# A change to a kernel

A Trainium2 kernel in Tile. Each change is traced through the code before it is run; then its result is given, and at the end why.

## The inputs

From the reference program:

~~~python
D_MODEL = 1024
BATCH = 1
SEQ = 256
DEPTH = 2
HEAD_DIM = 64
A_Q_HEADS = 8
A_KV_HEADS = 2
WINDOW = 128
B_HEADS = 8
WIN_ROWS = 8
WIN_COLS = 16
QCOLS = 16
KCOLS = QCOLS + WIN_COLS
C_Q_HEADS = 8
C_KV_HEADS = 2
A_Q = A_Q_HEADS * HEAD_DIM
A_KV = A_KV_HEADS * HEAD_DIM
B_W = B_HEADS * HEAD_DIM
C_Q = C_Q_HEADS * HEAD_DIM
C_KV = C_KV_HEADS * HEAD_DIM
BRANCH_WIDTH = A_Q
N_BRANCH = 3
IN_SIZES = (A_Q, A_KV, A_KV, B_W, B_W, B_W, C_Q, C_KV, C_KV, N_BRANCH * D_MODEL)
N_IN = A_Q + 2 * A_KV + 3 * B_W + C_Q + 2 * C_KV + N_BRANCH * D_MODEL
D_FF = 2816
META = 16
BLOCK = 128
PAD_FRONT = BLOCK - META
GRID_W = 64
ROPE_THETA = 10000.0
EPS = 1e-6
NEG = -1e30
kernel_name = "hybrid_gated_window_neighbourhood_axial_encoder"
_drawn_inputs = setup_inputs
def setup_inputs(seed: int = 0) -> dict:
    key = jax.random.key(seed)
    ks = jax.random.split(key, 17)
    f32 = jnp.float32
    def nrm(k, shape, scale):
        return jax.random.normal(k, shape, f32) * scale
    def gain(k, shape):
        return 1.0 + 0.02 * jax.random.normal(k, shape, f32)
    return {
        "x": nrm(ks[0], (BATCH, SEQ, D_MODEL), 1.0),
        "meta_tokens": nrm(ks[1], (META, D_MODEL), 1.0),
        "ffn1_norm": gain(ks[2], (DEPTH, D_MODEL)),
        "ffn1_w_in": nrm(ks[3], (DEPTH, D_MODEL, 2 * D_FF), D_MODEL ** -0.5),
        "ffn1_w_out": nrm(ks[4], (DEPTH, D_FF, D_MODEL), D_FF ** -0.5),
        "mix_norm": gain(ks[5], (DEPTH, D_MODEL)),
        "w_in": nrm(ks[6], (DEPTH, D_MODEL, N_IN), D_MODEL ** -0.5),
        "sink_a": nrm(ks[7], (DEPTH, A_Q_HEADS), 0.5),
        "rpb_b": nrm(ks[8], (DEPTH, B_HEADS, 2 * WIN_ROWS - 1, 2 * WIN_COLS - 1), 0.1),
        "qnorm_c": gain(ks[9], (DEPTH, HEAD_DIM)),
        "knorm_c": gain(ks[10], (DEPTH, HEAD_DIM)),
        "w_branch": nrm(ks[11], (DEPTH, N_BRANCH, BRANCH_WIDTH, D_MODEL), BRANCH_WIDTH ** -0.5),
        "w_out": nrm(ks[12], (DEPTH, D_MODEL, D_MODEL), D_MODEL ** -0.5),
        "ffn2_norm": gain(ks[13], (DEPTH, D_MODEL)),
        "ffn2_w_in": nrm(ks[14], (DEPTH, D_MODEL, 2 * D_FF), D_MODEL ** -0.5),
        "ffn2_w_out": nrm(ks[15], (DEPTH, D_FF, D_MODEL), D_FF ** -0.5),
        "final_norm": gain(ks[16], (D_MODEL,)),
    }
def setup_inputs(seed=0):
    import zlib
    import numpy as np
    out = dict(_drawn_inputs(seed))
    spreads = {}
    factors = {'ffn1_norm': 4.481,
     'mix_norm': 8.0,
     'sink_a': 8.0,
     'rpb_b': 4.945,
     'qnorm_c': 8.0,
     'knorm_c': 8.0,
     'ffn2_norm': 4.929,
     'final_norm': 2.86}
    for name, (base, spread) in spreads.items():
        noise = np.random.default_rng([zlib.crc32(name.encode()), seed]).standard_normal(out[name].shape)
        drawn = base * np.exp(spread * noise) if base else spread * noise
        out[name] = __import__('jax').numpy.asarray(drawn.astype(out[name].dtype))
    for name, factor in factors.items():
        out[name] = (out[name] * factor).astype(out[name].dtype)
    return out
~~~

## The kernel

This version passes the check below. Parts that the changes do not touch are left out, as marked.

~~~python
import math
from contextlib import ExitStack
import numpy as np
import concourse.bass as bass
import concourse.tile as tile
from concourse import mybir
from concourse._compat import with_exitstack
F32 = mybir.dt.float32
F32R = mybir.dt.float32r
AF = mybir.ActivationFunctionType
ALU = mybir.AluOpType
AX = mybir.AxisListType.X
PSUM = bass.MemoryType.PSUM
D = 1024
DFF = 2816
DEPTH = 2
META = 16
GRID = 256
T = GRID + META
ROWS, COLS = 4, 64
HD = 64
EPS = 1e-6
NEG = -1e30
A_Q, A_KV = 0, 512
B_Q, B_K, B_V = 768, 1280, 1792
C_Q, C_KV = 2304, 2816
GATES = 3072
def _constants():
# ... lines 29 to 35 left out
    def angles(position, freq_index, dim):
        inv = (10000.0 ** (-(np.arange(0, dim, 2) / dim))).astype(np.float32)
        return (position[None, :].astype(np.float32) * inv[freq_index][:, None]).astype(np.float32)
# ... lines 39 to 46 left out
    def window(qpos):
        ok = (np.abs(qpos[:, None] - pos[None, :]) <= 128) | ~grid[None, :]
        return np.where(ok, 0.0, NEG)
    mask_a = [window(pos[i * 128:(i + 1) * 128]) for i in range(2)]
    mask_am = window(np.tile(pos[GRID:], 8))
    mask_b = []
    for i in range(2):
        qc = 32 * i + 31 - p // ROWS
        kc = np.tile(24 * i + np.arange(40), ROWS)
        start = np.clip(qc - 8, 0, COLS - 16)
        ok = (kc[None, :] >= start[:, None]) & (kc[None, :] < start[:, None] + 16)
        mask_b.append(np.concatenate([np.where(ok, 0.0, NEG), np.zeros((128, META))], axis=1))
# ... lines 59 to 71 left out
def encoder_kernel(ctx: ExitStack, tc: tile.TileContext, x, meta_tokens, ffn1_norm, ffn1_w_in, ffn1_w_out,
# ... lines 73 to 75 left out
    PE, ACT, DVE, POOL = nc.tensor, nc.scalar, nc.vector, nc.gpsimd
    _, where = _constants()
    NCONST = consts.shape[1]
    RAW, SPLIT, PTS = 4, 4, 4
    const = ctx.enter_context(tc.tile_pool(name="const", bufs=1))
    big = ctx.enter_context(tc.tile_pool(name="big", bufs=1))
    wts = ctx.enter_context(tc.tile_pool(name="wts", bufs=2))
    sb = ctx.enter_context(tc.tile_pool(name="sb", bufs=2))
    ps = ctx.enter_context(tc.tile_pool(name="ps", bufs=1, space=PSUM))
    counter = [0]
    def nm(s):
        counter[0] += 1
        return f"{s}{counter[0]}"
    def scr():
        return sb.tile([128, 2, T], F32, name=nm("scr"), tag="scr", bufs=5)
    def acc_tile():
        return ps.tile([128, 2, 512], F32, name=nm("acc"), tag="acc", bufs=2)
    def bank(tag, bufs=1):
        return ps.tile([128, 512], F32, name=nm(tag), tag=tag, bufs=bufs)
    def bc(ap, n):
        return ap[:, None, :].to_broadcast([ap.shape[0], n, ap.shape[1]])
    flip_copy = [0]
    def late_dma(dst, src):
        tc.keep_in_program_order(nc.sync.dma_start(dst, src))
    def evac(dst, src):
        flip_copy[0] ^= 1
        if flip_copy[0]:
            ACT.copy(dst, src)
        else:
            DVE.tensor_copy(dst, src)
    cst = const.tile([128, NCONST], F32, name="cst")
    n_id = where["ident"][1]
    ACT.dma_start(cst[:, :n_id], consts[:, :n_id])
    def C(name):
        a, b = where[name]
        return cst[:, a:b]
    ident, heads = C("ident"), C("heads")
    ones = const.tile([128, 128], F32, name="ones")
    POOL.memset(ones, 1.0)
    h = big.tile([128, 8, T], F32, name="h")
    def wide():
        return sb.tile([128, 4, T], F32, name=nm("p"), tag="p", bufs=3)
    def qk(*shape, dt=F32):
        n = math.prod(shape)
        t = sb.tile([128, 1408], dt, name=nm("qk"), tag="qk", bufs=6)[:, :n]
        names = " ".join("abcd"[:len(shape)])
        return t.rearrange(f"p ({names}) -> p {names}", **dict(zip("abcd", shape)))
    norm1 = sb.tile([128, 128], F32, name="norm1", tag="dg", bufs=2)[:16]
    ACT.dma_start(norm1, ffn1_norm.rearrange("l (k p) -> (l k) p", p=128))
    pt = bank("s", 3)
    for _ in range(10):
# ... lines 127 to 130 left out
    for half in range(2):
# ... lines 132 to 135 left out
    gcol = const.tile([128, 60], F32, name="gcol")
# ... lines 137 to 142 left out
    def load_pair(j):
        pt = bank("s", 3)
        for i in range(2):
            for k in range(2):
                c0 = (2 * j + k) * 128
                PE.transpose(pt[:, (2 * i + k) * 128:(2 * i + k + 1) * 128], x_nat[i][:, c0:c0 + 128], ident)
        hv = h[:, 2 * j:2 * j + 2, :GRID].rearrange("p k (c r) -> p k r c", r=ROWS)
        pv = pt.rearrange("p (i k r c) -> p i k r c", i=2, k=2, r=2)
        ACT.copy(hv[:, :, 0:2, :], pv[:, 0])
        DVE.tensor_copy(hv[:, :, 2:4, :], pv[:, 1])
    gshuf = const.tile([128, 4], F32, name="gshuf")
    swap16 = [(i + 16) % 32 for i in range(32)]
    sink = const.tile([128, DEPTH, 8], F32, name="sink")
    in_mixer = [False]
    unit_no = [0]
    def lo_engine():
        unit_no[0] += 1
        return POOL if in_mixer[0] and unit_no[0] % 3 == 0 else DVE
    def unit(nk, loads, pairs=False):
        n = nk * 256
        raw = wts.tile([128, 1024], F32, name=nm("raw"), tag="raw", bufs=RAW)
        hi = wts.tile([128, 1024], F32R, name=nm("hi"), tag="hi", bufs=SPLIT)
        lo = wts.tile([128, 1024], F32R, name=nm("lo"), tag="lo", bufs=SPLIT)
        for dst, src in loads:
# ... lines 167 to 178 left out
    def plain(w, r0, nk, c0):
        units = []
        while nk:
            n = min(nk, 4)
            units.append(unit(n, [(lambda t, n=n: t.rearrange("p (k c) -> p k c", k=n),
                                   w[r0:r0 + n * 128, c0:c0 + 256].rearrange("(k p) c -> p k c", p=128))]))
            r0 += n * 128
            nk -= n
        return units
    def head_pairs(w, c0, half):
        units = []
        for r0 in (0, 512):
            loads = []
            for g in range(2):
                src = w[r0:r0 + 512, c0 + g * 256 + half * 128:c0 + g * 256 + half * 128 + 128]
                loads.append((lambda t, g=g: t.rearrange("p (k g c) -> p k g c", k=4, g=2)[:, :, g, :],
                              src.rearrange("(k p) c -> p k c", p=128)))
            units.append(unit(4, loads, pairs=True))
        return units
    def branch_rows(w, c0, paired):
        if not paired:
            return plain(w, 0, 4, c0)
        src = w[:, c0:c0 + 256].rearrange("(g t p) c -> g p t c", g=2, t=4)
        return [unit(4, [(lambda t, g=g: t[g * HD:(g + 1) * HD].rearrange("p (k c) -> p k c", k=4), src[g])
                         for g in range(2)])]
    def mm(acc, units, xh, xl, xk, n):
        rows = [(hi, lo, kk) for hi, lo in units for kk in range(hi.shape[1])]
        for k, (hi, lo, kk) in enumerate(rows):
            if isinstance(xh, list):
                rh, rl = xh[k // 4][:, k % 4, :n], xl[k // 4][:, k % 4, :n]
            else:
                rh, rl = xh[:, xk + k, :n], xl[:, xk + k, :n]
            for m in range(2):
                o = acc[:, m, :n]
                a, b = hi[:, kk, m * 128:(m + 1) * 128], lo[:, kk, m * 128:(m + 1) * 128]
                PE.matmul(o, a, rh, start=k == 0, stop=False)
                PE.matmul(o, a, rl, start=False, stop=False)
                PE.matmul(o, b, rh, start=False, stop=k == len(rows) - 1)
    def residual(mp, units, xh, xl, n, nxt):
        a = acc_tile()
        mm(a, units, xh, xl, 0, n)
        hv = h[:, 2 * mp:2 * mp + 2, :n]
        DVE.scalar_tensor_tensor(hv, a[:, :, :n], 0.5, hv, op0=ALU.mult, op1=ALU.add)
        if nxt is not None:
            nxt.pair(mp, n)
    def split(hi, lo, src):
        ACT.copy(hi, src)
        DVE.tensor_tensor(lo, src, hi.bitcast(F32), op=ALU.subtract)
    def rsqrt(dst, v, tmp):
        ACT.activation(dst, v, AF.Sqrt)
        DVE.reciprocal(dst, dst)
        DVE.tensor_tensor(tmp, dst, dst, op=ALU.mult)
        DVE.tensor_tensor(tmp, tmp, v, op=ALU.mult)
        DVE.tensor_scalar(tmp, tmp, -0.5, 1.5, op0=ALU.mult, op1=ALU.add)
        DVE.tensor_tensor(dst, dst, tmp, op=ALU.mult)
    class Norm:
        def __init__(self, g0):
            self.g0 = g0
            self.xh = big.tile([128, 8, T], F32R, name=nm("xh"), tag="xh")
            self.xl = big.tile([128, 8, T], F32R, name=nm("xl"), tag="xl")
            self.ss = big.tile([128, 2, T], F32, name=nm("ss"), tag="ss")
# ... lines 240 to 253 left out
        def finish(self, n):
            pt = bank("s", 3)
            for i in range(2):
                PE.matmul(pt[:, :n], ones, self.ss[:, i, :n], start=i == 0, stop=i == 1)
            r = big.tile([128, T], F32, name=nm("rstd"), tag="rstd", bufs=1)
            t = scr()
            DVE.tensor_scalar(t[:, 0, :n], pt[:, :n], 1.0 / D, EPS, op0=ALU.mult, op1=ALU.add)
            rsqrt(r[:, :n], t[:, 0, :n], t[:, 1, :n])
            return r
    def other_gains():
        grows = sb.tile([128, 128], F32, name="grows", tag="dg", bufs=2)[:44]
        for i, g in enumerate((mix_norm, ffn2_norm)):
            late_dma(grows[16 * i:16 * i + 16], g.rearrange("l (k p) -> (l k) p", p=128))
        late_dma(grows[32:40], final_norm.rearrange("(k p) -> k p", p=128))
        for i, g in enumerate((qnorm_c, knorm_c)):
            late_dma(grows[40 + 2 * i:42 + 2 * i].rearrange("l (r d) -> l r d", r=2),
                     g[:, None, :].to_broadcast([DEPTH, 2, HD]))
        pt = bank("pv")
        PE.transpose(pt[:, :44], grows, ident[:44, :44])
        DVE.tensor_copy(gcol[:, 16:], pt[:, :44])
        DVE.stream_shuffle(gshuf, gcol[:, 56:60], swap16)
    def ffn(w1, w2, norm, nxt, n, first=None):
        r = rb = None
        for half, (k0, nk) in enumerate(((0, 12), (12, 10))):
            hh = big.tile([128, 12, T], F32R, name=nm("hh"), tag="hh")
            hl = big.tile([128, 12, T], F32R, name=nm("hl"), tag="hl")
            for j in range(nk // 2):
# ... lines 281 to 286 left out
                mm(ua, plain(w1, 0, 8, DFF + (k0 + 2 * j) * 128), norm.xh, norm.xl, 0, n)
                g = scr()[:, :, :n]
                gate, up = ga[:, :, :n], ua[:, :, :n]
                if half == 0 and j == 0:
                    u = scr()[:, :, :n]
                    ACT.copy(g, gate)
                    ACT.copy(u, up)
                    gate, up = g, u
                DVE.tensor_tensor(g, gate, rb, op=ALU.mult)
# ... lines 296 to 298 left out
                split(hh[:, 2 * j:2 * j + 2, :n], hl[:, 2 * j:2 * j + 2, :n], g)
            if first and not half:
                other_gains()
            for mp in range(4):
                residual(mp, plain(w2, k0 * 128, nk, mp * 256), hh, hl, n, nxt if half else None)
    def small(shape=(128, 8)):
        return sb.tile(list(shape), F32, name=nm("sm"), tag="sm", bufs=14)
    def scores(p, i, s, den, mx, add, start, scale):
        n = s.shape[1]
        if scale is None:
            DVE.tensor_tensor_reduce(p[:, i, :n], s, add, -0.125, start, op0=ALU.add, op1=ALU.min,
                                     accum_out=mx[:, i:i + 1])
            ACT.activation(p[:, i, :n], p[:, i, :n], AF.Exp, bias=mx[:, i:i + 1], scale=-1.0,
                           accum_out=den[:, i:i + 1])
        else:
            DVE.tensor_reduce(mx[:, i:i + 1], s, axis=AX, op=ALU.max)
            DVE.tensor_scalar(mx[:, i:i + 1], mx[:, i:i + 1], scale, -1.0, op0=ALU.mult, op1=ALU.mult)
            ACT.activation(p[:, i, :n], s, AF.Exp, bias=mx[:, i:i + 1], scale=scale, accum_out=den[:, i:i + 1])
    def add_sinks(den, mx, sinks, n):
        e = small()
        DVE.tensor_tensor(e[:, :n], sinks, mx[:, :n], op=ALU.add)
        ACT.activation(e[:, :n], e[:, :n], AF.Exp)
        DVE.tensor_tensor(den[:, :n], den[:, :n], e[:, :n], op=ALU.add)
    def normalise(p, den):
        n = p.shape[1]
        DVE.reciprocal(den[:, :n], den[:, :n])
        DVE.tensor_tensor(p, p, den[:, :n, None].to_broadcast([128, n, p.shape[2]]), op=ALU.mult)
    def backwards(ap, blocks):
        return bass.AP(tensor=ap.tensor, offset=ap.offset + 127, ap=[list(ap.ap[0]), [128, blocks], [-1, 128]])
    def weighted(pv, vm, pmt, both, of_tile):
        for t in range(4 if vm is not None else 0):
            PE.matmul(pv[:, t * 128:(t + 1) * 128], vm[:, t * 128:(t + 1) * 128], pmt, start=t == 0, stop=False)
        for t, pts in enumerate(both):
            for kt in range(2):
                for g in range(2):
                    a, b = of_tile(t, g, kt, pts)
                    PE.matmul(pv[g * HD:(g + 1) * HD, t * 128:(t + 1) * 128], a, b,
                              start=vm is None and kt == 0, stop=kt == 1 and (vm is None or t == 3))
    def spread_meta(dst, src):
        DVE.tensor_tensor(dst, src, C("head_of")[:, :, None].to_broadcast([128, 8, HD]), op=ALU.mult)
    def v_prep(vt, meta_queries):
        vrep = sb.tile([128, 8, META], F32, name=nm("vrep"), tag="vrep", bufs=1)
        DVE.tensor_copy(vrep, vt[:, None, GRID:].to_broadcast([128, 8, META]))
        pt = bank("s", 3)
        for i in range(2):
            PE.transpose(pt[:, i * 128:(i + 1) * 128], vt[:, i * 128:(i + 1) * 128], ident)
        PE.transpose(pt[:, 256:384], vrep.rearrange("p a b -> p (a b)"), ident)
        v01 = sb.tile([128, 2, 128], F32, name=nm("v01"), tag="v01", bufs=2)
        DVE.tensor_copy(v01, pt[:, :256].rearrange("p (a b) -> p a b", a=2))
        vm = sb.tile([128, 8, HD], F32, name=nm("vm"), tag="vm", bufs=2)
        vv = pt[:, 256:384].rearrange("p (g d) -> p g d", g=2)
        for t in range(4):
            DVE.tensor_tensor(vm[:, 2 * t:2 * t + 2, :], vv,
                              C("head_of")[:, 2 * t:2 * t + 2, None].to_broadcast([128, 2, HD]), op=ALU.mult)
        v16 = None
        if meta_queries:
            PE.transpose(pt[:META, 384:512], vt[:, GRID:], ident)
            v16 = sb.tile([META, 128], F32, name=nm("v16"), tag="v16", bufs=1)
            DVE.tensor_copy(v16, pt[:META, 384:512])
        return v01, vm.rearrange("p h d -> p (h d)"), v16
    def grouped(br, q, kk, vt, oh, ol, masks, mask_m, sinks, sink_m, rq, meta_queries):
        v01, vm, v16 = v_prep(vt, meta_queries)
        if rq is None:
            nsink = small()
            DVE.tensor_scalar(nsink, sinks, -1.0, None, op0=ALU.mult)
        def products(qi, half, pm):
            p, mx, den = wide(), small(), small()
            for i in range(4):
                t, g = 2 * half + i // 2, i % 2
                s = bank("s", 3)[:, :T]
                PE.matmul(s, q[g * HD:(g + 1) * HD, t, qi * 128:(qi + 1) * 128], kk[g * HD:(g + 1) * HD, :],
                          start=True, stop=True)
                if rq is None:
                    scores(p, i, s, den, mx, masks[qi], nsink[:, 4 * g + t:4 * g + t + 1], None)
                else:
                    c = qi * 8 + 2 * t + g
                    scores(p, i, s, den, mx, None, None, rq[:, c:c + 1])
            if rq is None:
                e = small()
                DVE.tensor_copy(e[:, :4].rearrange("p (t g) -> p t g", g=2),
                                sinks.rearrange("p (g t) -> p t g", g=2)[:, 2 * half:2 * half + 2, :])
                add_sinks(den, mx, e[:, :4], 4)
            normalise(p[:, :, :GRID], den)
            DVE.tensor_tensor(pm[:, 4 * half:4 * half + 4], p[:, :, GRID:],
                              den[:, :4, None].to_broadcast([128, 4, META]), op=ALU.mult)
            return p
        def turned(p):
            both = []
            for t2 in range(2):
                pt = bank("s", 3)
                for g in range(2):
                    for kt in range(2):
                        PE.transpose(pt[:, (2 * g + kt) * 128:(2 * g + kt + 1) * 128],
                                     p[:, 2 * t2 + g, kt * 128:(kt + 1) * 128], ident)
                pts = sb.tile([128, 512], F32, name=nm("pts"), tag="pts", bufs=PTS)
                ACT.copy(pts, pt)
                both.append(pts)
            return both
        def values(qi, pm, both):
            pmt = sb.tile([128, 128], F32, name=nm("pmt"), tag="pmt", bufs=2)
            pt = bank("s", 3)
            PE.transpose(pt[:, :128], pm.rearrange("p a b -> p (a b)"), ident)
            DVE.tensor_copy(pmt, pt[:, :128])
            pv = bank("pv")
            weighted(pv, vm, pmt, both, lambda t, g, kt, pts: (
                v01[:, kt, g * HD:(g + 1) * HD], pts[:, (2 * g + kt) * 128:(2 * g + kt + 1) * 128]))
            sl = (slice(None), slice(4 * br, 4 * br + 4), slice(qi * 128, (qi + 1) * 128))
            split(oh[sl], ol[sl], pv.rearrange("p (t q) -> p t q", t=4))
        def meta_products():
            qm = sb.tile([128, 4, META], F32, name=nm("qm"), tag="qm", bufs=1)
            DVE.tensor_copy(qm, q[:, :, GRID:])
            qm = qm.rearrange("p t j -> p (t j)")
            s = bank("s", 3)[:, :T]
            for g in range(2):
                PE.matmul(s[g * HD:(g + 1) * HD, :], qm[g * HD:(g + 1) * HD, :], kk[g * HD:(g + 1) * HD, :],
                          start=True, stop=True)
            p = sb.tile([128, 1, T], F32, name=nm("pq"), tag="pq", bufs=1)
            den, mx = small(), small()
            nsm = None
            if rq is None:
                nsm = small()[:, :1]
                DVE.tensor_scalar(nsm, sink_m, -1.0, None, op0=ALU.mult)
            scores(p, 0, s, den, mx, mask_m, nsm, None if rq is None else rq[:, 16:17])
            if rq is None:
                add_sinks(den, mx, sink_m, 1)
            normalise(p[:, 0:1, :], den)
            return p
        last = None
        for qi in range(2):
            pm = sb.tile([128, 8, META], F32, name=nm("pm"), tag="pm", bufs=2)
            done = []
            for half in range(2):
                p = products(qi, half, pm)
                if last is not None:
                    last()
                yield
                last = lambda p=p, qi=qi, half=half, pm=pm, done=done: (
                    done.extend(turned(p)), values(qi, pm, done) if half else None)
        if meta_queries:
            p = meta_products()
        last()
        if not meta_queries:
            return
        yield
        pt = bank("s", 3)
        for kt in range(2):
            PE.transpose(pt[:, kt * 128:(kt + 1) * 128], p[:, 0, kt * 128:(kt + 1) * 128], ident)
        PE.transpose(pt[:META, 256:384], p[:, 0, GRID:], ident)
        pts = sb.tile([128, 512], F32, name=nm("pts"), tag="pts", bufs=PTS)
        evac(pts[:, :256], pt[:, :256])
        evac(pts[:META, 256:384], pt[:META, 256:384])
        pv = bank("pv")
        for g in range(2):
            o = pv[g * HD:(g + 1) * HD, :HD]
            for kt in range(2):
                PE.matmul(o, v01[:, kt, g * HD:(g + 1) * HD], pts[:, kt * 128 + g * HD:kt * 128 + (g + 1) * HD],
                          start=kt == 0, stop=False)
            PE.matmul(o, v16[:, g * HD:(g + 1) * HD], pts[:META, 256 + g * HD:256 + (g + 1) * HD],
                      start=False, stop=True)
        sl = (slice(None), slice(4 * br, 4 * br + 4), slice(GRID, T))
        split(oh[sl], ol[sl], pv[:, :4 * META].rearrange("p (t j) -> p t j", t=4))
    KB, KH = 176, 88
    def bias_load(l, qi):
        raw = qk(8, KB)
        POOL.memset(raw[:, :, 160:], 0.0)
        for a in range(4):
            for kr in range(4):
                off = l * 8 * 465 + (kr + a + 4) * 31 - (16 if qi == 0 else 24)
                src = bass.AP(tensor=rpb_b.tensor, offset=rpb_b.offset + off, ap=[[1, 32], [465, 8], [1, 40]])
                nc.sync.dma_start(raw[a::4, :, kr * 40:(kr + 1) * 40], src)
        DVE.scalar_tensor_tensor(raw, raw, 8.0, bc(C(f"mask_b{qi}"), 8), op0=ALU.mult, op1=ALU.add)
        return raw
    def neighbourhood(biases, q, kb, vb, oh, ol, meta_queries):
        vk = []
        for qi in range(2):
            for kt in range(2):
                pt = bank("s", 3)
                for t in range(4):
                    PE.transpose(pt[:KH, t * 128:(t + 1) * 128], vb[:, t, qi, kt * KH:(kt + 1) * KH], ident)
                a = sb.tile([KH, 512], F32, name=nm("vk"), tag="vk", bufs=4)
                evac(a, pt[:KH, :])
                vk.append(a)
        if meta_queries:
            vrep = sb.tile([128, 4, 8, META], F32, name=nm("vrb"), tag="pts", bufs=PTS)
            DVE.tensor_copy(vrep, vb[:, :, 0, None, 160:].to_broadcast([128, 4, 8, META]))
            pt = bank("s", 3)
            for t in range(4):
                PE.transpose(pt[:, t * 128:(t + 1) * 128], vrep[:, t].rearrange("p a b -> p (a b)"), ident)
            vm = sb.tile([128, 8, HD], F32, name=nm("vm"), tag="vm", bufs=2)
# ... lines 488 to 490 left out
            pm = sb.tile([128, 8, META], F32, name=nm("pm"), tag="pm", bufs=2)[:META]
            for g in range(2):
                s = bank("s", 3)
                for t in range(4):
                    PE.matmul(s[:META, t * META:(t + 1) * META], q[g * HD:(g + 1) * HD, t, GRID:],
                              kb[g * HD:(g + 1) * HD, t, 0, 160:], start=True, stop=True)
                sv = s[:META, :4 * META].rearrange("p (t j) -> p t j", t=4)
                DVE.tensor_reduce(mx[:META, 4 * g:4 * g + 4], sv, axis=AX, op=ALU.max)
                DVE.tensor_tensor(pm.rearrange("p (t g) j -> p t g j", g=2)[:, :, g, :], sv,
                                  mx[:META, 4 * g:4 * g + 4, None].to_broadcast([META, 4, META]), op=ALU.subtract)
            ACT.activation(pm, pm, AF.Exp, scale=0.125)
            DVE.tensor_reduce(den[:META], pm, axis=AX, op=ALU.add)
# ... lines 503 to 506 left out
            pmt = sb.tile([128, 128], F32, name=nm("pmt"), tag="pmt", bufs=2)
            DVE.tensor_copy(pmt[:, :META], pt[:, :META])
            pv = bank("pv")
            for t in range(4):
                PE.matmul(pv[:, t * META:(t + 1) * META], vm[:, t * 128:(t + 1) * 128], pmt[:, :META],
                          start=True, stop=True)
            sl = (slice(None), slice(4, 8), slice(GRID, T))
            split(oh[sl], ol[sl], pv[:, :4 * META].rearrange("p (t j) -> p t j", t=4))
        def products(qi, half):
            p, mx, den = wide(), small(), small()
            for i in range(4):
                t, g = 2 * half + i // 2, i % 2
                s = bank("s", 3)[:, :KB]
                PE.matmul(s, q[g * HD:(g + 1) * HD, t, qi * 128:(qi + 1) * 128],
                          kb[g * HD:(g + 1) * HD, t, qi, :], start=True, stop=True)
                scores(p, i, s, den, mx, biases[qi][:, 2 * t + g, :], 3.0e38, None)
            normalise(p[:, :, :KB], den)
            return p
        def turned(p):
            both = []
            for t2 in range(2):
                pt = bank("s", 3)
                for g in range(2):
                    for kt in range(2):
                        PE.transpose(pt[:KH, (2 * g + kt) * 128:(2 * g + kt + 1) * 128],
                                     p[:, 2 * t2 + g, kt * KH:(kt + 1) * KH], ident)
                pts = sb.tile([128, 512], F32, name=nm("pts"), tag="pts", bufs=PTS)
                ACT.copy(pts[:KH].rearrange("p (b q) -> p b q", b=4), backwards(pt[:KH], 4))
                both.append(pts)
            return both
        def values(qi, both):
            pv = bank("pv")
            weighted(pv, None, None, both, lambda t, g, kt, pts: (
                vk[2 * qi + kt][:, (2 * t + g) * HD:(2 * t + g + 1) * HD],
                pts[:KH, (2 * g + kt) * 128:(2 * g + kt + 1) * 128]))
            sl = (slice(None), slice(4, 8), slice(qi * 128, (qi + 1) * 128))
            split(oh[sl], ol[sl], pv.rearrange("p (t q) -> p t q", t=4))
        last = None
        for qi in range(2):
            done = []
            for half in range(2):
                p = products(qi, half)
                if last is not None:
                    last()
                yield
                last = lambda p=p, qi=qi, half=half, done=done: (
                    done.extend(turned(p)), values(qi, done) if half else None)
        last()
    def mixer(l, norm, nxt, last):
        w = w_in[l]
        n_out = GRID if last else T
        if l == 0:
            late_dma(cst[:, n_id:], consts[:, n_id:])
            late_dma(sink, sink_a.partition_broadcast(128))
        biases = [bias_load(l, qi) for qi in range(2)]
        r = norm.finish(T)
        rb = bc(r, 2)
        xh, xl = norm.xh, norm.xl
        oh = big.tile([128, 12, T], F32R, name=nm("oh"), tag="hh")
        ol = big.tile([128, 12, T], F32R, name=nm("ol"), tag="hl")
        def proj(wt, n=T):
            a = acc_tile()
            mm(a, wt, xh, xl, 0, n)
            return a
        def q_tile():
            return qk(4, T)
        def kv_tile(tag):
            return sb.tile([128, T], F32, name=nm(tag), tag=tag, bufs=2)
        vb, kb = qk(4, 2, KB), qk(4, 2, KB)
        qb = q_tile()
        for dst, c0 in ((vb, B_V), (kb, B_K)):
            for half in range(2):
                a = proj(plain(w, 0, 8, c0 + half * 256))
                for qi in range(2):
                    t0 = qi * 96
                    for m in range(2):
                        DVE.tensor_tensor(
                            dst[:, 2 * half + m, qi, :160].rearrange("p (r c) -> p r c", r=4),
                            a[:, m, t0:t0 + 160].rearrange("p (c r) -> p r c", r=4),
                            r[:, t0:t0 + 160].rearrange("p (c r) -> p r c", r=4), op=ALU.mult)
                    DVE.tensor_tensor(dst[:, 2 * half:2 * half + 2, qi, 160:], a[:, :, GRID:T],
                                      bc(r[:, GRID:], 2), op=ALU.mult)
        for half in range(2):
            a = proj(plain(w, 0, 8, B_Q + half * 256), n_out)
            for qi in range(2):
                o = qb[:, 2 * half:2 * half + 2, qi * 128:(qi + 1) * 128]
                back = bass.AP(tensor=o.tensor, offset=o.offset + 127, ap=[list(o.ap[0]), list(o.ap[1]), [-1, 128]])
                DVE.tensor_tensor(back, a[:, :, qi * 128:(qi + 1) * 128], bc(r[:, qi * 128:(qi + 1) * 128], 2),
                                  op=ALU.mult)
            if not last:
                DVE.tensor_tensor(qb[:, 2 * half:2 * half + 2, GRID:], a[:, :, GRID:T], bc(r[:, GRID:], 2),
                                  op=ALU.mult)
        tab = None
        def rope_a(dst, src, m):
            n = src.shape[2]
            t = scr()[:, :m, :n]
            for qd in range(4):
                s0, d0 = 32 * qd, 32 * (qd ^ 1)
                DVE.tensor_tensor(t[d0:d0 + 32], src[s0:s0 + 32], bc(tab[s0:s0 + 32, 1, :n], m), op=ALU.mult)
            DVE.tensor_tensor(dst, src, bc(tab[:, 0, :n], m), op=ALU.mult)
            POOL.tensor_tensor(dst, dst, t, op=ALU.add)
        ka, va = kv_tile("k"), kv_tile("v")
        qa, qc = [None], [None]
        def a_keys():
            nonlocal tab
            tab = scr()
            DVE.tensor_tensor(tab[:, 0, :], C("cos_a"), r, op=ALU.mult)
            DVE.tensor_tensor(tab[:, 1, :], C("sin_a"), r, op=ALU.mult)
            a = proj(plain(w, 0, 8, A_KV))
            rope_a(ka[:, None, :], a[:, 0:1, :T], 1)
            DVE.tensor_tensor(va, a[:, 1, :T], r, op=ALU.mult)
        def a_queries(half):
            if not half:
                qa[0] = q_tile()
            a = proj(head_pairs(w, A_Q, half), n_out)
            rope_a(qa[0][:, 2 * half:2 * half + 2, :n_out], a[:, :, :n_out], 2)
        def mix_a():
            sink_m = None
            if not last:
                t8 = small()
                DVE.tensor_tensor(t8, sink[:, l, :], C("head_of"), op=ALU.mult)
                sink_m = sb.tile([128, 8], F32, name=nm("sinkm"), tag="sinkm", bufs=1)[:, :1]
                DVE.tensor_reduce(sink_m, t8, axis=AX, op=ALU.add)
            return grouped(0, qa[0], ka, va, oh, ol, (C("mask_a0"), C("mask_a1")), C("mask_am"), sink[:, l, :],
                           sink_m, None, not last)
        rq, rqv, t24 = (sb.tile([128, 24], F32, name=nm(x), tag=x, bufs=1) for x in ("rq", "rqv", "t24"))
        sqm = sb.tile([128, 4, META], F32, name=nm("sqm"), tag="sqm", bufs=1)
        kc, vc = kv_tile("k"), kv_tile("v")
        def rope_c(dst, u, col, m):
            n = u.shape[2]
            t = scr()[:, :m, :n]
            tb = scr()
            DVE.tensor_scalar(tb[:, 0, :], C("cos_c"), gcol[:, 56 + col:57 + col], None, op0=ALU.mult)
            DVE.tensor_scalar(tb[:, 1, :], C("sin_c"), gshuf[:, col:col + 1], None, op0=ALU.mult)
            DVE.stream_shuffle(t, u, swap16)
            POOL.tensor_tensor(dst, u, bc(tb[:, 0, :n], m), op=ALU.mult)
            DVE.tensor_tensor(t, t, bc(tb[:, 1, :n], m), op=ALU.mult)
            DVE.tensor_tensor(dst, dst, t, op=ALU.add)
        def c_keys():
            a = proj(plain(w, 0, 8, C_KV))
            u = scr()
            DVE.tensor_tensor(u[:, 0, :], a[:, 0, :T], r, op=ALU.mult)
            DVE.tensor_tensor(vc, a[:, 1, :T], r, op=ALU.mult)
            ACT.activation(u[:, 1, :], u[:, 0, :], AF.Square)
            for i in range(2):
                PE.matmul(a[:, i, T:T + 136], heads, u[:, 1, i * 136:(i + 1) * 136], start=True, stop=True)
            v2 = scr()
            rk = scr()
            DVE.tensor_scalar(v2[:, 0, :].rearrange("p (a b) -> p a b", a=2), a[:, :, T:T + 136], 1.0 / HD, EPS,
                              op0=ALU.mult, op1=ALU.add)
            rsqrt(rk[:, 0, :], v2[:, 0, :], v2[:, 1, :])
            rope_c(kc[:, None, :], u[:, 0:1, :], 2 + l, 1)
            DVE.tensor_tensor(kc, kc, rk[:, 0, :], op=ALU.mult)
        def c_queries(half):
            if not half:
                qc[0] = q_tile()
            a = proj(head_pairs(w, C_Q, half), n_out)
            u, sq = scr()[:, :, :n_out], scr()[:, :, :n_out]
            DVE.tensor_tensor(u, a[:, :, :n_out], rb[:, :, :n_out], op=ALU.mult)
            ACT.activation(sq, u, AF.Square)
            for i in range(2):
                for qi in range(2):
                    c0 = T + qi * 4 + i * 2
                    PE.matmul(a[:, 0, c0:c0 + 2], sq[:, i, qi * 128:(qi + 1) * 128], heads[:, ::HD],
                              start=True, stop=True)
            DVE.tensor_copy(rqv[:, :16].rearrange("p (q h c) -> p q h c", q=2, h=2)[:, :, half, :],
                            a[:, 0, T:T + 8].rearrange("p (q c) -> p q c", q=2))
            if not last:
                DVE.tensor_copy(sqm[:, 2 * half:2 * half + 2, :], sq[:, :, GRID:])
                if half:
                    for g in range(2):
                        rows = slice(g * HD, (g + 1) * HD)
                        PE.matmul(a[rows, 1, T:T + 1], sqm[rows].rearrange("p t j -> p (t j)"), ones[rows, :1],
                                  start=True, stop=True)
                    DVE.tensor_copy(rqv[:, 16:17], a[:, 1, T:T + 1])
            rope_c(qc[0][:, 2 * half:2 * half + 2, :n_out], u, l, 2)
            if half:
                nq = 16 if last else 17
                DVE.tensor_scalar(rqv[:, :nq], rqv[:, :nq], 1.0 / HD, EPS, op0=ALU.mult, op1=ALU.add)
                rsqrt(rq[:, :nq], rqv[:, :nq], t24[:, :nq])
                DVE.tensor_scalar(rq[:, :nq], rq[:, :nq], 0.125, None, op0=ALU.mult)
        def mix_c():
            return grouped(2, qc[0], kc, vc, oh, ol, None, None, None, None, rq, not last)
        tot, halves = [], []
        def gated(b, mp):
            if not tot:
                tot.extend(qk(4, T) for _ in range(2))
            if b == 2 and not halves:
                halves.extend([qk(4, T, dt=F32R) for _ in range(2)] for _ in range(2))
            g = sb.tile([128, 2, T], F32, name=nm("gate"), tag="gate", bufs=2)[:, :, :n_out]
            a = proj(plain(w, 0, 8, GATES + b * D + mp * 256), n_out)
            DVE.tensor_tensor(g, a[:, :, :n_out], rb[:, :, :n_out], op=ALU.mult)
            ACT.activation(g, g, AF.Tanh, scale=0.5)
            a = acc_tile()
            mm(a, branch_rows(w_branch[l, b], mp * 256, b != 1), oh, ol, 4 * b, n_out)
            i, j = divmod(2 * mp, 4)
            tt = tot[i][:, j:j + 2, :n_out]
            DVE.scalar_tensor_tensor(tt if b == 1 else g, g, 1.0, a[:, :, :n_out], op0=ALU.add, op1=ALU.mult)
            if b == 0:
                POOL.tensor_tensor(tt, tt, g, op=ALU.add)
            elif b == 2:
                DVE.tensor_tensor(tt, tt, g, op=ALU.add)
                split(halves[0][i][:, j:j + 2, :n_out], halves[1][i][:, j:j + 2, :n_out], tt)
        def weave(attention, others):
            for _ in attention:
                if others:
                    others.pop(0)()
        others = [a_keys, lambda: a_queries(0), lambda: a_queries(1), c_keys]
        weave(neighbourhood(biases, qb, kb, vb, oh, ol, not last), others)
        others += [lambda: c_queries(0), lambda: c_queries(1)]
        others += [lambda mp=mp: gated(1, mp) for mp in range(4)]
        weave(mix_a(), others)
        others += [lambda mp=mp: gated(0, mp) for mp in range(4)]
        weave(mix_c(), others)
        others += [lambda mp=mp: gated(2, mp) for mp in range(4)]
        for work in others:
            work()
        mh, ml = halves
        for mp in range(4):
            residual(mp, plain(w_out[l], 0, 8, mp * 256), mh, ml, n_out, nxt)
    class Final:
        def __init__(self):
            self.ss = big.tile([128, 2, T], F32, name=nm("ss"), tag="ss")
            self.y = [wide().rearrange("p k t -> p (k t)")[:, :D] for _ in range(2)]
        def pair(self, j, n):
            self.sq = scr() if j else self.ss
            ACT.activation(self.sq[:, :, :n], h[:, 2 * j:2 * j + 2, :n], AF.Square)
            if j in (1, 2):
                POOL.tensor_tensor(self.ss[:, :, :n], self.ss[:, :, :n], self.sq[:, :, :n], op=ALU.add)
            for k in (2 * j, 2 * j + 1):
                ACT.activation(h[:, k, :n], h[:, k, :n], AF.Copy, scale=gcol[:, 48 + k:49 + k])
            if j % 2:
                self.half(j // 2)
        def half(self, j):
            self.pt = []
            for qi in range(2):
                pt = bank("s", 3)
                for k in range(4):
                    PE.transpose(pt[:, k * 128:(k + 1) * 128], h[:, 4 * j + k, qi * 128:(qi + 1) * 128], ident)
                self.pt.append(pt)
                if j == 0:
                    evac(self.y[qi][:, :512], pt)
        def finish(self):
            dst = out[0].rearrange("(r q c) d -> q c r d", r=ROWS, q=2)
            st = bank("s", 3)
            for qi in range(2):
                for i in range(4):
                    PE.matmul(st[:, qi:qi + 1], (self.ss, self.sq)[i // 2][:, i % 2, qi * 128:(qi + 1) * 128],
                              ones[:, :1], start=i == 0, stop=i == 3)
            v, r, t = small(), small(), small()
            DVE.tensor_scalar(v[:, :2], st[:, :2], 1.0 / D, EPS, op0=ALU.mult, op1=ALU.add)
            rsqrt(r[:, :2], v[:, :2], t[:, :2])
            for qi in range(2):
                rc = r[:, qi:qi + 1]
                DVE.tensor_scalar(self.y[qi][:, :512], self.y[qi][:, :512], rc, None, op0=ALU.mult)
                ACT.activation(self.y[qi][:, 512:], self.pt[qi], AF.Copy, scale=rc)
                (nc.sync if qi == 0 else ACT).dma_start(dst[qi], self.y[qi])
    norm = Norm(0)
    load_pair(0)
# ... lines 766 to 770 left out
    for l in range(DEPTH):
        last = l == DEPTH - 1
        nxt = Norm(16 + 8 * l)
        ffn(ffn1_w_in[l], ffn1_w_out[l], norm, nxt, T, first if l == 0 else None)
        norm, nxt = nxt, Norm(32 + 8 * l)
        in_mixer[0] = True
        mixer(l, norm, nxt, last)
        in_mixer[0] = False
        norm, nxt = nxt, (Final() if last else Norm(8))
        ffn(ffn2_w_in[l], ffn2_w_out[l], norm, nxt, GRID if last else T)
        norm = nxt
    norm.finish()
_INS = ['x', 'meta_tokens', 'ffn1_norm', 'ffn1_w_in', 'ffn1_w_out', 'mix_norm', 'w_in', 'sink_a', 'rpb_b',
        'qnorm_c', 'knorm_c', 'w_branch', 'w_out', 'ffn2_norm', 'ffn2_w_in', 'ffn2_w_out', 'final_norm']
_OUTS = [((1, 256, 1024), 'float32')]
def kernel(**inputs):
# ... lines 787 to 792 left out
    for name, a in given.items():
        arrays[f"in_{name}_dram"] = a
        args.append(nc.dram_tensor(f"in_{name}_dram", a.shape, mybir.dt.from_np(a.dtype), kind="ExternalInput").ap())
    for i, (shape, dtype) in enumerate(_OUTS):
        dt = mybir.dt.from_np(np.dtype(dtype))
        args.append(nc.dram_tensor(f"out_{i}_dram", shape, dt, kind="ExternalOutput").ap())
# ... lines 799 to 804 left out
~~~

## The check

Each version is built for the chip and then run in the instruction-level simulator with its race detector on. The run must end, and the outputs must be finite and agree with the reference within bounds. A version can fail by a data race, a semaphore race, a deadlock, NaN or inf, wrong values, a read of memory that it has not written, or a refusal by the build. The simulator fills memory that was never written with NaN and refuses most reads of bytes that still belong to an earlier tile. Tile gives a tile its slot at its first write; tiles of one tag take their slots in the order in which the code first writes them, while other ready work may be reordered; a deadlock over slots is found when the kernel is built.

## Change 1, to the kernel above

~~~diff
--- before.py
+++ after.py
@@ -336,6 +336,22 @@
                               start=vm is None and kt == 0, stop=kt == 1 and (vm is None or t == 3))
     def spread_meta(dst, src):
         DVE.tensor_tensor(dst, src, C("head_of")[:, :, None].to_broadcast([128, 8, HD]), op=ALU.mult)
+    def stack_q(qs, src):
+        n = src.shape[2]
+        for g in range(2):
+            own, other = slice(g * HD, (g + 1) * HD), slice((1 - g) * HD, (2 - g) * HD)
+            dst = qs[:, g, :, :n]
+            ACT.copy(dst[own], src[own])
+            DVE.tensor_tensor(dst[other], src[own], dst[own].bitcast(F32), op=ALU.subtract)
+    def stack_k(src):
+        ks = qk(4, T, dt=F32R)
+        for g in range(2):
+            own, other = slice(g * HD, (g + 1) * HD), slice((1 - g) * HD, (2 - g) * HD)
+            for rows in (own, other):
+                ACT.copy(ks[rows, g, :], src[own])
+            for rows in (own, other):
+                DVE.tensor_tensor(ks[rows, 2 + g, :], src[own], ks[own, g, :].bitcast(F32), op=ALU.subtract)
+        return ks
     def v_prep(vt, meta_queries):
         vrep = sb.tile([128, 8, META], F32, name=nm("vrep"), tag="vrep", bufs=1)
         DVE.tensor_copy(vrep, vt[:, None, GRID:].to_broadcast([128, 8, META]))
@@ -366,8 +382,9 @@
             for i in range(4):
                 t, g = 2 * half + i // 2, i % 2
                 s = bank("s", 3)[:, :T]
-                PE.matmul(s, q[g * HD:(g + 1) * HD, t, qi * 128:(qi + 1) * 128], kk[g * HD:(g + 1) * HD, :],
-                          start=True, stop=True)
+                for part in range(2):
+                    PE.matmul(s, q[half][:, g, i // 2, qi * 128:(qi + 1) * 128], kk[:, 2 * part + g, :],
+                              start=part == 0, stop=part == 1)
                 if rq is None:
                     scores(p, i, s, den, mx, masks[qi], nsink[:, 4 * g + t:4 * g + t + 1], None)
                 else:
@@ -405,13 +422,17 @@
             sl = (slice(None), slice(4 * br, 4 * br + 4), slice(qi * 128, (qi + 1) * 128))
             split(oh[sl], ol[sl], pv.rearrange("p (t q) -> p t q", t=4))
         def meta_products():
-            qm = sb.tile([128, 4, META], F32, name=nm("qm"), tag="qm", bufs=1)
-            DVE.tensor_copy(qm, q[:, :, GRID:])
-            qm = qm.rearrange("p t j -> p (t j)")
+            qm = sb.tile([128, 2, 2, HD], F32R, name=nm("qm"), tag="qm", bufs=1)
+            POOL.memset(qm.bitcast(F32), 0.0)
+            for g in range(2):
+                for half in range(2):
+                    DVE.tensor_copy(qm[:, g, g, half * 32:half * 32 + 32].rearrange("p (t j) -> p t j", t=2),
+                                    q[half][:, g, :, GRID:])
             s = bank("s", 3)[:, :T]
             for g in range(2):
-                PE.matmul(s[g * HD:(g + 1) * HD, :], qm[g * HD:(g + 1) * HD, :], kk[g * HD:(g + 1) * HD, :],
-                          start=True, stop=True)
+                for part in range(2):
+                    PE.matmul(s, qm[:, g].rearrange("p a b -> p (a b)"), kk[:, 2 * part + g, :],
+                              start=g + part == 0, stop=g + part == 2)
             p = sb.tile([128, 1, T], F32, name=nm("pq"), tag="pq", bufs=1)
             den, mx = small(), small()
             nsm = None
@@ -475,7 +496,7 @@
                 pt = bank("s", 3)
                 for t in range(4):
                     PE.transpose(pt[:KH, t * 128:(t + 1) * 128], vb[:, t, qi, kt * KH:(kt + 1) * KH], ident)
-                a = sb.tile([KH, 512], F32, name=nm("vk"), tag="vk", bufs=4)
+                a = sb.tile([128, 2 * T], F32, name=nm("vk"), tag="vk", bufs=4)[:KH, :512]
                 evac(a, pt[:KH, :])
                 vk.append(a)
         if meta_queries:
@@ -558,6 +579,7 @@
         if l == 0:
             late_dma(cst[:, n_id:], consts[:, n_id:])
             late_dma(sink, sink_a.partition_broadcast(128))
+        vb = qk(4, 2, KB)
         biases = [bias_load(l, qi) for qi in range(2)]
         r = norm.finish(T)
         rb = bc(r, 2)
@@ -572,7 +594,7 @@
             return qk(4, T)
         def kv_tile(tag):
             return sb.tile([128, T], F32, name=nm(tag), tag=tag, bufs=2)
-        vb, kb = qk(4, 2, KB), qk(4, 2, KB)
+        kb = qk(4, 2, KB)
         qb = q_tile()
         for dst, c0 in ((vb, B_V), (kb, B_K)):
             for half in range(2):
@@ -605,21 +627,24 @@
                 DVE.tensor_tensor(t[d0:d0 + 32], src[s0:s0 + 32], bc(tab[s0:s0 + 32, 1, :n], m), op=ALU.mult)
             DVE.tensor_tensor(dst, src, bc(tab[:, 0, :n], m), op=ALU.mult)
             POOL.tensor_tensor(dst, dst, t, op=ALU.add)
-        ka, va = kv_tile("k"), kv_tile("v")
-        qa, qc = [None], [None]
+        va = kv_tile("v")
+        ka, kc, qa, qc = [], [], [], []
         def a_keys():
             nonlocal tab
-            tab = scr()
+            tab = sb.tile([128, 2, T], F32, name=nm("tab"), tag="tab", bufs=1)
             DVE.tensor_tensor(tab[:, 0, :], C("cos_a"), r, op=ALU.mult)
             DVE.tensor_tensor(tab[:, 1, :], C("sin_a"), r, op=ALU.mult)
             a = proj(plain(w, 0, 8, A_KV))
-            rope_a(ka[:, None, :], a[:, 0:1, :T], 1)
+            kf = scr()
+            rope_a(kf[:, 0:1, :], a[:, 0:1, :T], 1)
             DVE.tensor_tensor(va, a[:, 1, :T], r, op=ALU.mult)
+            ka.append(stack_k(kf[:, 0, :]))
         def a_queries(half):
-            if not half:
-                qa[0] = q_tile()
             a = proj(head_pairs(w, A_Q, half), n_out)
-            rope_a(qa[0][:, 2 * half:2 * half + 2, :n_out], a[:, :, :n_out], 2)
+            qf = scr()[:, :, :n_out]
+            rope_a(qf, a[:, :, :n_out], 2)
+            qa.append(qk(2, 2, T, dt=F32R))
+            stack_q(qa[half], qf)
         def mix_a():
             sink_m = None
             if not last:
@@ -627,11 +652,11 @@
                 DVE.tensor_tensor(t8, sink[:, l, :], C("head_of"), op=ALU.mult)
                 sink_m = sb.tile([128, 8], F32, name=nm("sinkm"), tag="sinkm", bufs=1)[:, :1]
                 DVE.tensor_reduce(sink_m, t8, axis=AX, op=ALU.add)
-            return grouped(0, qa[0], ka, va, oh, ol, (C("mask_a0"), C("mask_a1")), C("mask_am"), sink[:, l, :],
+            return grouped(0, qa, ka[0], va, oh, ol, (C("mask_a0"), C("mask_a1")), C("mask_am"), sink[:, l, :],
                            sink_m, None, not last)
         rq, rqv, t24 = (sb.tile([128, 24], F32, name=nm(x), tag=x, bufs=1) for x in ("rq", "rqv", "t24"))
         sqm = sb.tile([128, 4, META], F32, name=nm("sqm"), tag="sqm", bufs=1)
-        kc, vc = kv_tile("k"), kv_tile("v")
+        vc = kv_tile("v")
         def rope_c(dst, u, col, m):
             n = u.shape[2]
             t = scr()[:, :m, :n]
@@ -655,11 +680,11 @@
             DVE.tensor_scalar(v2[:, 0, :].rearrange("p (a b) -> p a b", a=2), a[:, :, T:T + 136], 1.0 / HD, EPS,
                               op0=ALU.mult, op1=ALU.add)
             rsqrt(rk[:, 0, :], v2[:, 0, :], v2[:, 1, :])
-            rope_c(kc[:, None, :], u[:, 0:1, :], 2 + l, 1)
-            DVE.tensor_tensor(kc, kc, rk[:, 0, :], op=ALU.mult)
+            kf = scr()
+            rope_c(kf[:, 0:1, :], u[:, 0:1, :], 2 + l, 1)
+            DVE.tensor_tensor(kf[:, 0, :], kf[:, 0, :], rk[:, 0, :], op=ALU.mult)
+            kc.append(stack_k(kf[:, 0, :]))
         def c_queries(half):
-            if not half:
-                qc[0] = q_tile()
             a = proj(head_pairs(w, C_Q, half), n_out)
             u, sq = scr()[:, :, :n_out], scr()[:, :, :n_out]
             DVE.tensor_tensor(u, a[:, :, :n_out], rb[:, :, :n_out], op=ALU.mult)
@@ -679,18 +704,22 @@
                         PE.matmul(a[rows, 1, T:T + 1], sqm[rows].rearrange("p t j -> p (t j)"), ones[rows, :1],
                                   start=True, stop=True)
                     DVE.tensor_copy(rqv[:, 16:17], a[:, 1, T:T + 1])
-            rope_c(qc[0][:, 2 * half:2 * half + 2, :n_out], u, l, 2)
+            qf = scr()[:, :, :n_out]
+            rope_c(qf, u, l, 2)
+            qc.append(qk(2, 2, T, dt=F32R))
+            stack_q(qc[half], qf)
             if half:
                 nq = 16 if last else 17
                 DVE.tensor_scalar(rqv[:, :nq], rqv[:, :nq], 1.0 / HD, EPS, op0=ALU.mult, op1=ALU.add)
                 rsqrt(rq[:, :nq], rqv[:, :nq], t24[:, :nq])
                 DVE.tensor_scalar(rq[:, :nq], rq[:, :nq], 0.125, None, op0=ALU.mult)
         def mix_c():
-            return grouped(2, qc[0], kc, vc, oh, ol, None, None, None, None, rq, not last)
+            return grouped(2, qc, kc[0], vc, oh, ol, None, None, None, None, rq, not last)
         tot, halves = [], []
         def gated(b, mp):
-            if not tot:
-                tot.extend(qk(4, T) for _ in range(2))
+            if b == 1:
+                tot.append(sb.tile([128, 2 * T], F32, name=nm("tot"), tag="vk", bufs=4).rearrange(
+                    "p (m t) -> p m t", m=2))
             if b == 2 and not halves:
                 halves.extend([qk(4, T, dt=F32R) for _ in range(2)] for _ in range(2))
             g = sb.tile([128, 2, T], F32, name=nm("gate"), tag="gate", bufs=2)[:, :, :n_out]
@@ -700,7 +729,7 @@
             a = acc_tile()
             mm(a, branch_rows(w_branch[l, b], mp * 256, b != 1), oh, ol, 4 * b, n_out)
             i, j = divmod(2 * mp, 4)
-            tt = tot[i][:, j:j + 2, :n_out]
+            tt = tot[mp][:, :, :n_out]
             DVE.scalar_tensor_tensor(tt if b == 1 else g, g, 1.0, a[:, :, :n_out], op0=ALU.add, op1=ALU.mult)
             if b == 0:
                 POOL.tensor_tensor(tt, tt, g, op=ALU.add)
@@ -711,7 +740,7 @@
             for _ in attention:
                 if others:
                     others.pop(0)()
-        others = [a_keys, lambda: a_queries(0), lambda: a_queries(1), c_keys]
+        others = [a_keys, c_keys, lambda: a_queries(0), lambda: a_queries(1)]
         weave(neighbourhood(biases, qb, kb, vb, oh, ol, not last), others)
         others += [lambda: c_queries(0), lambda: c_queries(1)]
         others += [lambda mp=mp: gated(1, mp) for mp in range(4)]
~~~

### Trace

1. The hunks in order.
 - `stack_q` and `stack_k` are new. `stack_k` takes a `qk` tile in F32R.
 - `products` in `grouped`: one F32 matmul over 64 rows becomes two F32R matmuls over 128 rows into the same `s` bank.
 - `meta_products`: `qm` becomes `[128, 2, 2, HD]` F32R, is zeroed by Pool, and four matmuls write one `s`.
 - `vk` grows from 512 to 544 columns and all 128 partitions.
 - `vb` is named before the biases.
 - `tab` leaves `scr` for its own tag. The `"k"` tag disappears. `kf` and `qf` use `scr`; stacked K and Q use `qk`.
 - `tot` becomes four tiles of tag `vk`, and `c_keys` moves before `a_queries`.

2. Does `stack_q` compute a split? For g=0, own is rows 0-63 and other is 64-127. `ACT.copy(dst[own], src[own])` writes the rounded part, and DVE writes `src[own] - dst[own]` to the other rows. For g=1 the halves swap. Shapes are `[64, 2, n]` on both sides. The two SBUF inputs start at the same partition, so the quadrant warning of the Trainium skill's VectorE page does not apply. An output on other partitions is already the form of `t[d0:d0 + 32]` in `rope_a`.

3. `stack_k`: for g=0, slot 0 gets the high part of rows 0-63 in both halves, and slot 2 gets the remainder in both halves. g=1 fills slots 1 and 3. Each remainder reads `ks[own, g, :]`, written by the ACT copies just above through the same tile, so Tile records the dependency. All four slots by 128 rows by 272 columns are written before a matmul reads them.

4. Product by hand for g=0. With part 0, `kk[:, 0, :]` gives q_hi·k_hi + q_lo·k_hi. With part 1, `kk[:, 2, :]` gives q_hi·k_lo + q_lo·k_lo. The sum is the whole product. For g=1, rows 64-127 hold q_hi, rows 0-63 hold q_lo, and slots 1 and 3 repeat group 1 on both halves. The index `q[half][:, g, i // 2, ...]` matches t = 2·half + i//2, since `qf` has the two t of that half. `start=part == 0, stop=part == 1` is one group in its own bank. PE writes land in issue order.

5. Meta queries. Formerly output row g·64 + t·16 + j. Now `qm[:, g, g, half*32:...]` puts t=2·half+t' at column half·32 + t'·16 + j, and flattening adds g·64: the same row. Columns of the other group are zero, so adding both groups' matmuls leaves each row with its own K. The flags over (g, part) are: start at (0,0) only, stop at (1,1) only. (0,1), (1,0) accumulate over all 128 rows and 272 columns already started. The copy covers both high and low rows of `q`. With `meta_queries` true, n_out is 272, so `GRID:` was written.

6. Is the zeroing legal? `POOL.memset(qm.bitcast(F32), 0.0)` writes SBUF in F32, and an F32R matmul then reads those zeros. The bits are exact in either dtype. Whether the builder demands that every writer of an F32R operand be typed F32R cannot be told from the printed lines, and the Trainium skill does not say. This stays a refusal risk. The WAW with the DVE copies is a Tile dependency.

7. Slots of `qk` (6), by first write: raw0, raw1, vb, kb, qb, ka fill all six. Naming `vb` earlier writes nothing, so it does not change this order.
 - Then kc. `neighbourhood` yields after products(0,0), (0,1), (1,0), (1,1), and c_keys runs at the second yield. vb was last read in the transposes and `vrep` at the top, and raw0 last in products(0,1). Two slots come free without later code.
 - qa0 at yield 3 takes the other.
 - qa1 at yield 4 follows products(1,1), after which raw1, kb and qb are done.
 - qc0 and qc1 in `mix_a`: live are ka, kc, qa0, qa1, qc0, qc1, exactly six.
 - The four `halves` start at gated(2,0). In layer 0 the pops are 4, 5, 5, ending with gated(0,3), so `mix_c` is already emitted. In layer 1 they are 4, 4, 4. ka, qa0, qa1 and the C tiles release earlier. No circular wait.

8. Slots of `scr` (5). c_keys writes first u, v2, rk, tb, t, kf: six. v2 ends with `rsqrt`, before `rope_c` writes kf; u, rk, tb, t, kf are five. c_queries has u, sq, tb, t, qf: five. `tab` no longer holds one, which offsets the new kf and qf. a_keys holds only kf and t. All fit.

9. `tab`, one slot: written in a_keys, read by both a_queries, released before layer 1 writes it. `vk`, four slots: the neighbourhood's four end with its final `last()`. gated(1,0) is the third pop of `mix_a`, after that. gated(1,mp) appends in mp order, so `tot[mp]` exists for b=0 and b=2, and b=1 writes it before the b=0 add. The size 2·272 matches `(m t)` with m=2. Layer 1's `vk` waits only for tot's last reads in gated(2). `tt` spans `:n_out`, and so do its readers.

10. Do the lists hold values when read? `mix_a()` is called after four pops of the first weave, so `ka[0]` and both qa exist. `mix_c()` is called after `mix_a`, whose first two pops are c_queries. `kc[0]` exists. Yes.

11. Space, in bytes per partition.
 - const: the names printed give 128+128+4·272+3·272+2·176+8 = 2520 columns, 10080; plus 512+256+32+64 = 10944.
 - big: 3·8704+2·2176/2+2·13056+1088 = 26112+2176+26112+1088 = 55488. wts: 49152.
 - sb: scr 10880, p 13056, qk 33792, dg 1024, sm 448, vrep 512, v01 2048, vm 4096, v16 512, pts 8192, pmt 1024, qm 1024, pq 1088, pm 1024, v 2176, tab 2176, sinkm 32, rq/rqv/t24 288, sqm 256, gate 4352, vk 8704: 96704.
 - Total 212288 against about 212,800, leaving about 500. The change adds 2176+768+512 and removes 2176: net 1280. Left-out lines of `_constants` and tiles in left-out lines could add to the sum, so it fits only if they add no new tag of size.

12. Shapes and banks. PSUM tags are unchanged: acc 2·2, s 3, pv 1 make 8 banks. The `vk` slice `[:KH, :512]` matches `pt[:KH, :]`. Pool in `rope_a`/`rope_c` touches only SBUF. Stationary width is 128 and moving 272, both within one bank.

13. Weighing. No race, slot cycle, unwritten read or wrong index was found. The riskiest new access is the accumulated `s` in `meta_products`, closed by `start=g + part == 0, stop=g + part == 2` with the zeroed `qm`. What remains is a build refusal, by the F32-typed memset or by the thin space margin. The forecast is a pass.

Verdict before the run: it passes the check (chance of passing: 71 in 100).

### Result

The version passed the check. It also gave the right result on a Trainium2 chip.

## Why change 1 passed

A near version deadlocked:

~~~text
DeadlockException: Deadlock detected!
Tile qm690_4764 (needed by I-4765, InstMemset from kernel.py::426) is waiting for a slot of tag 'qm' of pool 'sb' (bufs=1); all of that tag's slots are held by qm561_3988.
Tile scr396_3079 (needed by I-3085, InstTensorTensor from kernel.py::667) is waiting for a slot of tag 'scr' of pool 'sb' (bufs=5); all of that tag's slots are held by scr364_2886, scr393_3064, scr395_3071, scr397_3080, scr398_3081.
Tile hi525_3751 (needed by I-3754, InstTensorCopy from kernel.py::176) is waiting for a slot of tag 'hi' of pool 'wts' (bufs=4); all of that tag's slots are held by hi467_3436, hi470_3445, hi493_3573, hi496_3582.
[cut]
~~~

From that version to this one:

~~~diff
--- before.py
+++ after.py
@@ -632,5 +632,5 @@
         def a_keys():
             nonlocal tab
-            tab = scr()
+            tab = sb.tile([128, 2, T], F32, name=nm("tab"), tag="tab", bufs=1)
             DVE.tensor_tensor(tab[:, 0, :], C("cos_a"), r, op=ALU.mult)
             DVE.tensor_tensor(tab[:, 1, :], C("sin_a"), r, op=ALU.mult)
~~~

The tight place is the `scr` tag with `bufs=5`. `others = [a_keys, c_keys, ...]` puts `c_keys` between the writes of `tab` and its readers in `a_queries`. Inside `c_keys`, `v2` ends with `rsqrt`. When `rope_c` first writes `kf`, though, `u`, `rk`, `tb` and `t` are still live. With `kf` that makes five, which is exactly the tag's count. The line `tab = sb.tile([128, 2, T], F32, name=nm("tab"), tag="tab", bufs=1)` keeps the table out of that count.

The near version differs only there, with `tab = scr()`, so six are needed. Its message fits: `scr396` waits at an `InstTensorTensor`, and the five slots are held by `scr364`, `scr393`, `scr395`, `scr397` and `scr398`. By creation order these are likely `kf` waiting on `tab`, `u`, `rk`, `t` and `tb`; `scr394`, likely `v2`, is absent because it was released. `tab` is released only after `a_queries(1)`, whose own `scr` tiles are first written after `kf`, so the wait closes on itself. The `qm` and `hi` lines are likely queued behind this.

The ordering rule is the stated Tile rule: a slot is given at first write, in code order within a tag. The slot holders come from the message.

The trace in hindsight. The forecast was right. Step 8 decided it: it counted `u`, `rk`, `tb`, `t` and `kf` as five and noted that `tab` no longer holds one. Step 13 named `meta_products` as the riskiest access instead, though the near version's deadlock shows the `scr` count was the tight one. The sum in step 11 recounts to 212288 bytes, leaving about 500, but it rested on left-out lines and assumed constant widths; the pass settles that the kernel fits. The pass also settles the doubt in step 6: the build accepts the zeroing through `qm.bitcast(F32)` before F32R matmuls.

To carry over. When work is reordered between the write of a long-lived tile and its last reader, count that tile together with every tile of its tag live in the moved work, at each first write, against `bufs`.
